# A change to a kernel

A Trainium2 kernel in raw Bass. Each change is traced through the code before it is run; then its result is given, and at the end why.

## The inputs

From the reference program:

~~~python
D_MODEL = 1024
BATCH = 1
SEQ = 1024
DEPTH = 1
N_MIXERS = 2
N_SB_LAYERS = (DEPTH + N_MIXERS - 1) // N_MIXERS
N_NSA_LAYERS = DEPTH // N_MIXERS
N_HEADS = 16
HEAD_DIM = 64
MIX_WIDTH = N_HEADS * HEAD_DIM
N_KV_HEADS = 4
GROUP = N_HEADS // N_KV_HEADS
SB_IN = 3 * MIX_WIDTH
NSA_IN = MIX_WIDTH + 6 * N_KV_HEADS * HEAD_DIM + 3 * N_HEADS
D_FF = ((8 * D_MODEL + 2) // 3 + 255) // 256 * 256
PLE_DIM = 256
Q_BLOCK = 128
REL_BUCKETS = 32
REL_MAX_DIST = 128
CMP_LEN = 32
CMP_STRIDE = 16
CMP_HIDDEN = 256
SEL_LEN = 64
SEL_TOPK = 16
WINDOW = 512
FORCED_SCORE = 100.0
EPS = 1e-6
_first_inputs = first_inputs
_narrow_inputs = first_inputs
EXPAND = 2
D_INNER = EXPAND * D_MODEL
D_CONV = D_INNER // 2
D_RET = D_INNER - D_CONV
RET_HEADS = 4
RET_QK_DIM = 256
RET_V_DIM = D_RET // RET_HEADS
CONV_WIDTH = 31
CHUNK = 128
ROPE_BASE = 10000.0
NORM_EPS = 1e-6
N_IN = 3 * D_CONV + 2 * RET_HEADS * RET_QK_DIM + 2 * D_RET
_first_inputs_2 = second_inputs
CHUNK_3 = 64
def setup_inputs(seed=0):
    out = dict(first_inputs(seed))
    for name, value in second_inputs(seed + 1).items():
        if name != "x":
            out[name + "_2"] = value
    for name, value in third_inputs(seed + 2).items():
        if name != "x":
            out[name + "_3"] = value
    return out
def setup_inputs(seed=0):
    import zlib
    import numpy as np
    out = dict(_drawn_inputs(seed))
    spreads = {}
    factors = {'conv_b_3': 2.71, 'ple_norm_w_3': 4.004}
    for name, (base, spread) in spreads.items():
        noise = np.random.default_rng([zlib.crc32(name.encode()), seed]).standard_normal(out[name].shape)
        drawn = base * np.exp(spread * noise) if base else spread * noise
        out[name] = __import__('jax').numpy.asarray(drawn.astype(out[name].dtype))
    for name, factor in factors.items():
        out[name] = (out[name] * factor).astype(out[name].dtype)
    return out
~~~

## The kernel

This version passes the check below. Parts that the changes do not touch are left out, as marked.

~~~python
from contextlib import ExitStack
import numpy as np
import concourse.bass as bass
from concourse import mybir
P = 128
D = 1024
KT = D // P
T = 1024
HALF = T // 2
F32 = mybir.dt.float32
F32R = mybir.dt.float32r
ACT = mybir.ActivationFunctionType
# ... lines 13 to 19 left out
EXP_AND_LN = 6
CONV_TAPS = 31
RET_HEADS, RET_DIM = 4, 256
CHUNKS = T // P
# ... lines 24 to 28 left out
S5_PAIRS = S5_GROUPS // 2
# ... lines 30 to 32 left out
SSD_HEADS, SSD_P, SSD_GROUPS, SSD_N = 16, 64, 4, 128
SSD_TAPS = 4
XBC_FIRST = 6
PHASES = [
    ("attn", 1, 4 * PAIRS, 128),
# ... lines 38 to 45 stand in the diff
PANEL0, UNIT0 = {}, {}
_p = _u = 0
for _name, _n, _dp, _du in PHASES:
    PANEL0[_name], UNIT0[_name] = _p, _u
# ... lines 50 to 58 left out
ATTN_COST = {"q": 4, "k": 4, "v": 4, "out": 1, "half": 0.5}
PAIR_LAG = 2
FIRST_FREED = [3, 4]
def pair_unit(m, th, paired=True):
# ... lines 63 to 66 left out
def attention_order():
# ... lines 68 to 83 left out
    for j, (within, names) in ATTN_FILL.items():
        keys = [key for name in names for key in project(name)]
        total, done, slot = sum(ATTN_COST[k] for k, _, _ in keys), 0, 0
        for s in range(16):
            fills[8 * j + s // 2, s % 2] = []
        for key in keys:
            slot = min(int(done * 2 * within / total), 2 * within - 1)
# ... lines 91 to 103 left out
TURN_UNIT, TURN_PANEL, TURN_FREED = {}, {}, []
# ... lines 105 to 108 left out
TAPS_STEP = 4
# ... lines 110 to 115 stand in the diff
    "ffn_first": [2, 4, 6, 8],
# ... lines 117 to 119 left out
    "ret": RET_FREED,
# ... lines 121 to 127 stand in the diff
    ("norm_mix", 8), ("norm_ffn", 8), ("norm_ple", 8), ("final_norm", 8),
# ... lines 129 to 139 left out
MATS = ["ones", "ident", "after", "upto", "masked"]
# ... lines 141 to 146 left out
for _i, (_name, _n) in enumerate(NORMS):
# ... lines 148 to 165 left out
def units(name, i=None):
    return Count(i, UNITS[name], UNIT0[name])
def panels(name, i=None):
    return Count(i, PANELS[name], PANEL0[name])
def build(nc, ins, out, last=None):
# ... lines 171 to 174 left out
    ctx = ExitStack()
    with ctx:
        sems = {}
        def S(name):
            if name not in sems:
                sems[name] = ctx.enter_context(nc.semaphore(name))
            return sems[name]
        def sb(name, shape, dt=F32, stack=ctx):
# ... lines 183 to 189 stand in the diff
        raw = sb("raw", [P, 2, KT, P])
        wh = sb("wh", [P, 2, KT, P], F32R)
        wl = sb("wl", [P, 2, KT, P], F32R)
# ... lines 193 to 197 left out
        with ExitStack() as st:
            identr = sb("identr", [P, P], F32R, st)
            maskr = sb("maskr", [P, P], F32R, st)
        dt = sb("dt", [P, CHUNKS, SSD_HEADS])
        da = sb("da", [P, CHUNKS, SSD_HEADS])
# ... lines 203 to 206 left out
        dtmp = sb("dtmp", [P, CHUNKS, SSD_HEADS])
        expA = sb("expA", [P, SSD_HEADS])
# ... lines 209 to 212 left out
        dec = sb("dec", [P, 3, CHUNKS, SSD_HEADS])
        s5c = sb("s5c", [P, 12, S5_PAIRS])
        s5p = sb("s5p", [P, 2, S5_TAU + 1, S5_PAIRS])
        M = {name: mats[:, i, :] for i, name in enumerate(MATS)}
        def col(name, i, n=1):
            return cols[:, COLS[name][0] + i:COLS[name][0] + i + n]
# ... lines 219 to 283 left out
        with ExitStack() as st:
            spill = sb("spill", [P, 2, T], F32, st)
            xc = sb("xc", [P, 2, T + SSD_TAPS - 1], F32, st)
# ... lines 287 to 292 stand in the diff
            b0 = sb("b0", [P, 2, 4, S5_H], F32, st)
# ... lines 294 to 297 left out
        with ExitStack() as st:
# ... lines 299 to 302 left out
            xd = sb("xd", [P, D], F32, st)
# ... lines 304 to 309 stand in the diff
            yd = sb("yd", [P, D], F32, st)
            gz = sb("gz", [P, D], F32, st)
            sq2 = sb("sq2", [P, D], F32, st)
        with ExitStack() as st:
# ... lines 314 to 324 left out
        spills = dram("spills", [3 * KT + 16, P, T])
        y_spill = dram("y_spill", [D, S5_TAU, S5_BLOCKS])
        h_spill = dram("h_spill", [P, KT, T])
# ... lines 328 to 333 left out
        for th, i in ret_steps:
# ... lines 335 to 352 left out
        def width(g):
# ... lines 354 to 360 left out
        def xbc_unit(e):
            return units("xbc_first") + 2 * e if e < XBC_FIRST else units("xbc") + 2 * (e - XBC_FIRST)
        def xbc_panel(e):
            return panels("xbc_first") + e if e < XBC_FIRST else panels("xbc") + (e - XBC_FIRST)
# ... lines 365 to 374 left out
        def evicted(eng, unit):
            eng.wait_ge(S(f"bank_free{unit.b % 2}"), unit.half(1))
        def produced(eng, unit):
            eng.wait_ge(S("unit_done"), unit.value(1))
        def all_evicted(eng, name):
            for b in range(2):
                eng.wait_ge(S(f"bank_free{b}"), (UNIT0[name] + TURNS[name] * UNITS[name]) // 2)
        @block.sync
        def _(sp):
            for s in range(2):
                sp.dma_start(raw[:, s].rearrange("p k n -> p (k n)"), wstream[s]).then_inc(S(f"panel_in{s}"), 16)
            def stream(first, last):
                with sp.Fori(first // 2, last // 2) as i:
                    for s in range(2):
                        sp.wait_ge(S("panel_split"), i * 2 + s - 1)
                        sp.dma_start(raw[:, s].rearrange("p k n -> p (k n)"), wstream[i * 2 + s]).then_inc(
                            S(f"panel_in{s}"), 16)
            def stream_one(q):
                sp.wait_ge(S("panel_split"), q - 1)
                sp.dma_start(raw[:, q % 2].rearrange("p k n -> p (k n)"), wstream[q]).then_inc(
# ... lines 395 to 397 left out
            else:
                q0 = PANEL0["s5_u"] + 4
                stream(2, q0)
                sp.wait_ge(S("norm_low"), SPLIT0["second_final"] + 2 * KT)
# ... lines 402 to 406 left out
                for q in range(q0, q1 + 6):
                    if q == q1:
                        for m in range(2):
                            sp.wait_ge(S(f"spilled{m}"), 4 * 16)
                    for tau in {q1: [0], q1 + 1: [1, 2], q1 + 2: [3, 4], q1 + 3: [5, 6], q1 + 4: [7]}.get(q, []):
# ... lines 412 to 429 stand in the diff
        def _(pool):
            nc.gpsimd.memset(eps[:, :], EPS).then_inc(S("eps"), 1)
            def split(panel, freed):
                slot = panel.b % 2
                pool.wait_ge(S(f"panel_in{slot}"), panel.half(1) * 16)
                if freed is not None:
                    pool.wait_ge(S("unit_done"), freed.value())
                nc.gpsimd.tensor_copy(wh[:, slot], raw[:, slot]).then_inc(S("panel_high"), 1)
                pool.wait_ge(S("panel_high"), panel.value(1))
# ... lines 439 to 475 left out
        def _(pe):
            def mm3(o, lh, ll, rh, rl, start, stop):
                nc.tensor.matmul(o, lh, rh, start=start, stop=False)
                nc.tensor.matmul(o, lh, rl, start=False, stop=False)
                return nc.tensor.matmul(o, ll, rh, start=False, stop=stop)
            def bank_free(unit):
                if unit.i is not None or unit.b >= 2:
                    pe.wait_ge(S(f"bank_free{unit.b % 2}"), unit.half())
            def split_done(panel):
                pe.wait_ge(S("panel_split"), panel.value(1))
            def tile(unit, slot, slabs, rhs, between=None, split=None):
                for th in range(2):
# ... lines 488 to 496 left out
                    mm.then_inc(S("unit_done"), 1)
            def tile_x(unit, panel, high=xh, low=xl, between=None, split=None):
                split_done(panel)
                tile(unit, panel.b % 2, range(KT), [(high[:, k, :], low[:, k, :]) for k in range(KT)], between, split)
            def first_pair(unit, panel, norm):
                split_done(panel + 1)
                slots = [(panel.b + m) % 2 for m in range(2)]
                for th in range(2):
                    t = slice(th * HALF, (th + 1) * HALF)
                    for step in range(KT + PAIR_LAG):
                        if step < KT:
                            pe.wait_ge(S("norm_low"), SPLIT0[norm] + th * KT + step + 1)
                        for m in range(2):
                            k = step - PAIR_LAG * m
                            if not 0 <= k < KT:
                                continue
                            if k == 0:
                                bank_free(unit + pair_unit(m, th))
                            mm = mm3(banks[m][:, :], wh[:, slots[m], k, :], wl[:, slots[m], k, :], xh[:, k, t],
# ... lines 516 to 532 stand in the diff
                    pe.wait_ge(S("w1_ready"), n)
                for c in range(2):
                    for p in range(4):
                        mm = nc.tensor.transpose(banks[2 + c][:, p * P:(p + 1) * P], pb[:, c, p, :, :], M["ident"])
# ... lines 537 to 568 left out
            def s5_outputs(n):
                pe.wait_ge(S("pc_ready"), n + 1)
                if n:
                    pe.wait_ge(S("s5_added"), n)
                else:
                    pe.wait_ge(S("s5_stored"), KT)
                for q in range(8):
                    rows = slice(q % 2 * S5_N, (q % 2 + 1) * S5_N)
                    for c in range(2):
                        mm = nc.tensor.matmul(banks[4 + q % 2][:, q // 2 * P + 1:(q // 2 + 1) * P],
                                              pb[rows, c, q // 2, :, :], s5[rows, c, 4 * n + q // 2, 0:S5_BLOCKS - 1],
                                              start=c == 0, stop=c == 1, skip_group_check=True)
                mm.then_inc(S("s5_carried"), 1)
            def norm_sum(name, k):
# ... lines 583 to 586 left out
                ones = M["ones"][:, 0:1]
# ... lines 588 to 634 left out
            def attn_project(key):
                kind, i, u = key
                unit, panel = a_unit(key), a_panel(key)
# ... lines 638 to 654 left out
                else:
# ... lines 656 to 661 left out
                    for m, s in enumerate(of):
                        slot = (panel.b + n // 4) % 2 if kind == "out" else panel.b % 2
# ... lines 664 to 717 left out
                mm.then_inc(S("value_done"), 1)
# ... lines 719 to 725 stand in the diff
                turn_weights(g, 0)
# ... lines 727 to 738 left out
            if "ffn_first" in run:
# ... lines 740 to 750 left out
                with pe.Fori(0, TURNS["ffn"]) as i:
                    unit, panel = units("ffn", i), panels("ffn", i)
# ... lines 753 to 782 left out
            def gate(name, split, norm):
                for p in range(KT):
                    tile_x(units(name) + 2 * p, panels(name) + p, split=split if p == 0 else None,
                           between=(lambda: norm_sum(norm, p - 2)) if p >= 2 else None)
# ... lines 787 to 800 left out
            def ret_v(hd, half):
                unit, panel = ret_unit("v", hd), ret_panel("v", hd)
# ... lines 803 to 852 left out
                        mm = nc.tensor.matmul(banks[2 + th][:, :], M["ones"], ot[:, m, th * HALF:(th + 1) * HALF],
                                              start=m == 0, stop=m == 1)
# ... lines 855 to 860 left out
                        mm = nc.tensor.matmul(banks[4][:, c:c + 1], qr[:, m, c * P:(c + 1) * P], M["ones"][:, 0:1],
                                              start=m == 0 and c == 0, stop=m == 1, skip_group_check=True)
# ... lines 863 to 878 left out
            def hidden_and_out(name, high, low, sem, norm, in_high=xh, in_low=xl, split=None):
                for kind, i in TURN_ORDER:
                    unit, panel = turn_unit(name, kind, i), panels(name) + TURN_PANEL[kind, i]
# ... lines 882 to 894 left out
                    nc.tensor.matmul(banks[2 + th][:, :], M["ones"], acc[:, th * HALF:(th + 1) * HALF],
                                     start=True, stop=True).then_inc(S("mean_sum"), 1)
# ... lines 897 to 904 left out
            if "s5_u" in run:
                plain("s5_u", "second_final", paired=True)
# ... lines 907 to 931 stand in the diff
                    mm = nc.tensor.transpose(banks[q // 4][:, q % 4 * P:(q % 4 + 1) * P], f[:, c % 2, q, :], M["ident"])
# ... lines 933 to 937 left out
                    mm = nc.tensor.transpose(banks[6][:, q * P:(q + 1) * P], f[:, c % 2, 8 + q, :], M["ident"])
# ... lines 939 to 944 left out
            def ssd_decays(c):
                pe.wait_ge(S("mt_ready"), c + 1)
                for q in range(4):
# ... lines 948 to 951 left out
                    nc.tensor.matmul(banks[seg_banks[q]][:, :], M["after"],
                                     mt[:, 4 * q:4 * q + 4, :].rearrange("p h t -> p (h t)"),
                                     start=True, stop=True).then_inc(S("seg_done"), 1)
# ... lines 955 to 989 left out
            def ssd_spread(c):
                pe.wait_ge(S("rs_inv"), c + 1)
                for g in range(SSD_GROUPS):
                    mm = nc.tensor.matmul(banks[1][:, g * P:(g + 1) * P], rv[:, 1, g:g + 1].broadcast_to([P, P]),
# ... lines 994 to 1000 stand in the diff
                ssd_decays(0)
                ssd_turn_b(0)
                for c in range(CHUNKS):
# ... lines 1004 to 1017 left out
                pe.wait_ge(S("ssd_low"), CHUNKS)
# ... lines 1019 to 1026 left out
        def _(act):
            A = nc.scalar.activation
            def load_functions(table_set):
                act.add_instruction(mybir.InstLoadActFuncSet(
                    name=nc.get_next_instruction_name(), act_func_set_id=table_set, engine=act.engine,
                    ins=[], outs=[]))
# ... lines 1033 to 1072 left out
            def attn_take(key):
# ... lines 1074 to 1076 left out
                if kind == "q":
# ... lines 1078 to 1081 left out
                    A(qT[:, i % 2, u * HALF:(u + 1) * HALF], banks[b][:, :], ACT.Copy, scale=HEAD_DIM ** -0.5
                      ).then_inc(S(f"bank_free{b}"), 1)
                else:
# ... lines 1085 to 1087 left out
                    A(vtok[:, i % 2, 2 * u:2 * u + 2, :], banks[u % 2][:, :].rearrange("p (c n) -> p c n", n=2 * P),
                      ACT.Copy).then_inc(S(f"bank_free{u % 2}"), 1)
# ... lines 1090 to 1095 left out
            for m in range(2):
                A(cf[:, :, m], col("c_2", 0, KT), ACT.Silu).then_inc(S("c_ready"), 1)
# ... lines 1098 to 1104 stand in the diff
                norm_square("mix", k)
            norm_root("mix")
# ... lines 1107 to 1120 left out
            def take_turned(g, c):
# ... lines 1122 to 1126 left out
                for a in range(2):
                    n = parts_before(g, c) + a
                    act.wait_ge(S("at_full"), n + 1)
                    A(at_[:, a, c * HALF:c * HALF + w], banks[6 + n % 2][:, :w], ACT.Copy).then_inc(S("at_ready"), 1)
# ... lines 1131 to 1133 left out
            A(s5c[:, 3, :], s5c[:, 2, :], ACT.Exp).then_inc(S("s5_act"), 1)
# ... lines 1135 to 1358 left out
            def spill_tile(unit, m, th, u, func, permuted):
                produced(act, unit + u)
                bank = (unit + u).b % 2
# ... lines 1362 to 1366 left out
                A(o, b, func).then_inc(S(f"bank_free{bank}"), 1)
            def spill_tiles(name, first, func, permuted=False, paired=False):
                for i in turns(act, 4):
# ... lines 1370 to 1375 left out
                    for m in range(2):
                        before = first // 2 + n if isinstance(n, int) else n + first // 2
                        if not (isinstance(n, int) and before == 0):
                            act.wait_ge(S(f"spilled{m}"), before * 16)
                        if not together:
                            for th in range(2):
                                spill_tile(unit, m, th, 2 * m + th, func, permuted)
# ... lines 1383 to 1394 stand in the diff
                        act.wait_ge(S("w3_in"), n * 128)
# ... lines 1396 to 1402 left out
                    else:
                        act.wait_ge(S("zeroed"), 2)
# ... lines 1405 to 1407 left out
                    for c in range(2):
                        mm = A(w1[:, n % 2, c], banks[2 + c][:, :].rearrange("p (q n) -> p q n", n=P), ACT.Copy)
                    mm.then_inc(S("w1_ready"), 1)
# ... lines 1411 to 1417 stand in the diff
                    mm.then_inc(S("s5_stored"), 1)
# ... lines 1419 to 1424 left out
                def silu(e):
                    act.wait_ge(S("xo_ready"), e + 1)
                    A(spill[:, e % 2, :], spill[:, e % 2, :], ACT.Silu).then_inc(S("xs_ready"), 1)
                    act.wait_ge(S("xs_ready"), e + 1)
# ... lines 1429 to 1434 stand in the diff
                    for th in range(2):
# ... lines 1436 to 1447 stand in the diff
                    for th in range(2):
                        produced(act, unit + th)
                        A(spill[:, m, th * HALF:(th + 1) * HALF], banks[th][:, :], ACT.Silu
                          ).then_inc(S(f"bank_free{th}"), 1)
                        if th == 0 and p < KT:
                            s5_kernel(p)
                    for th in range(2):
                        evicted(act, unit + th)
# ... lines 1456 to 1485 stand in the diff
                    act.wait_ge(S("yd_ready"), c)
                    act.wait_ge(S("xe_ready"), c)
                for q in range(2):
                    mm = A(xt[:, q * 512:(q + 1) * 512], banks[q][:, :], ACT.Copy)
                mm.then_inc(S("xt_ready"), 1)
# ... lines 1491 to 1496 stand in the diff
                    act.wait_ge(S("seg_done"), 4 * c + q + 1)
                    A(lt[:, 4 * q:4 * q + 4, :], banks[seg_banks[q]][:, :].rearrange("p (h t) -> p h t", t=P),
                      ACT.Exp).then_inc(S("lt_ready"), 1)
            def ssd_take_b(c):
# ... lines 1501 to 1503 left out
                A(bt[:, :], banks[6][:, :], ACT.Copy).then_inc(S("bt_ready"), 1)
# ... lines 1505 to 1515 left out
            def ssd_high(c):
                act.wait_ge(S("gn_ready"), c + 1)
# ... lines 1518 to 1526 stand in the diff
                    if c:
                        ssd_high(c - 1)
                    if c + 1 < CHUNKS:
# ... lines 1530 to 1538 left out
            if "glu" in run:
                act.wait_ge(S("ssd_low"), CHUNKS)
# ... lines 1541 to 1545 left out
                for k in range(KT):
# ... lines 1547 to 1555 left out
                    A(y5h[:, k, :], yg[:, k % 2, :], ACT.Copy).then_inc(S("yg_high"), 1)
# ... lines 1557 to 1594 left out
        def _(dve):
            V = nc.vector
            steps_done = 0
            def link(ins):
                nonlocal steps_done
                steps_done += 1
                ins.then_inc(S("vector_step"), 1)
                dve.wait_ge(S("vector_step"), steps_done)
# ... lines 1603 to 1631 left out
            def norm_split(name, gain, mode="split", src=h, taken={}):
                hn, n0 = nb["hn"], SPLIT0[name]
                spread = 2 * INV0[name]
                def scale(i):
# ... lines 1636 to 1972 left out
                        V.tensor_tensor(pt[:, s % 2, c0:c0 + P], banks[4 + s % 2][:, c0:c0 + P], M["upto"], ALU.mult
                                        ).then_inc(S("p_diag"), 1)
# ... lines 1975 to 2055 left out
            if "s5_u" in run:
# ... lines 2057 to 2088 left out
                def s5_product(n):
                    if n:
                        dve.wait_ge(S("s5_carried"), n)
                    complex_product(link, (pb[:, 0], pb[:, 1]), over_tau([bc[:, n, 2], bc[:, n, 3]]), powers(n, 1),
                                    tmp5, conj=True, last=S("pc_ready"))
                def s5_add(n):
                    dve.wait_ge(S("s5_carried"), n + 1)
                    for par in range(2):
                        y = u5[:, 8 * n + par:8 * n + 8:2, 1:]
# ... lines 2098 to 2109 stand in the diff
                    link(TT(new[:, 0], new[:, 0], t2[:, 1], ALU.subtract))
# ... lines 2111 to 2121 stand in the diff
                while m < S5_RUN:
                    last_ = [s5q[:, c, :, m - 1:m].broadcast_to([P, S5_PAIRS, m]) for c in range(2)]
                    tmp = [t[:, 0:S5_PAIRS * m].rearrange("p (q j) -> p q j", j=m) for t in flat5]
                    complex_product(link, [s5q[:, c, :, m:2 * m] for c in range(2)],
                                    [s5q[:, c, :, 0:m] for c in range(2)], last_, tmp)
                    m *= 2
                dve.wait_ge(S("bc_in"), 16)
# ... lines 2129 to 2146 stand in the diff
                for n in range(KT):
                    if n + 1 < KT:
                        s5_kernel(n + 1)
                    if n:
# ... lines 2151 to 2156 stand in the diff
                    next_run(g)
                for e in range(XBC_FIRST, 16):
                    xbc_taps(e)
                    if e < XBC_FIRST + 2:
                        for g in range(2):
                            next_run(4 + 2 * (e - XBC_FIRST) + g)
                    if e in S5_ADD_AFTER:
# ... lines 2164 to 2183 stand in the diff
                return t[:, 8 * q:8 * q + 8].unsqueeze(2).broadcast_to([P, 8, SSD_P])
# ... lines 2185 to 2215 left out
            def ssd_output(c):
# ... lines 2217 to 2229 left out
                V.tensor_tensor(ys[:, :], ys[:, :], yd[:, :], ALU.add).then_inc(S("ys_ready"), 1)
            def ssd_state(c):
# ... lines 2232 to 2235 left out
                for q in range(2):
                    y = state[:, q * 512:(q + 1) * 512]
                    mm = V.tensor_tensor(y, y, banks[6 + q][:, :], ALU.add)
                mm.then_inc(S("state_ready"), 1)
            gz8 = gz[:, :].rearrange("p (k t) -> p k t", t=P)
# ... lines 2241 to 2246 stand in the diff
                    mm = V.tensor_tensor(gz[:, q * 512:(q + 1) * 512], zf[:, c % 2, 4 * q:4 * q + 4, :].rearrange(
# ... lines 2248 to 2263 left out
            def ssd_low(c):
                t = slice(c * P, (c + 1) * P)
                dve.wait_ge(S("ssd_high"), c + 1)
                V.tensor_tensor(xl[:, :, t], gz8, xh[:, :, t].bitcast(F32), ALU.subtract).then_inc(S("ssd_low"), 1)
            if "ssd_out" in run:
# ... lines 2269 to 2276 left out
                for c in range(CHUNKS):
# ... lines 2278 to 2291 left out
                    if c + 1 < CHUNKS:
                        ssd_decay_x(c + 1)
                        ssd_direct(c + 1)
# ... lines 2295 to 2301 stand in the diff
                        produced(dve, units("ssd_out") + (2 * k + th))
                        TT(h[:, k, t], banks[th][:, :], h[:, k, t], ALU.add).then_inc(S(f"bank_free{th}"), 1)
# ... lines 2304 to 2343 left out
def lay_out(a):
    def tiles(w):
        k, n = w.shape
        return w.reshape(k // P, P, n // P, P).transpose(2, 1, 0, 3)
# ... lines 2348 to 2356 left out
    stream = []
# ... lines 2358 to 2380 left out
    for kind, hd in RET_ORDER:
        parts = {"qk": (3, 4), "v": (5,), "out": ()}[kind]
        stream += [w2[part * KT + 2 * hd + m] for part in parts for m in range(2)]
        if kind == "out":
            stream += list(o2[4 + hd])
    pw = tiles(a["conv_pw_2"][0])
    for kind, c in TURN_ORDER:
# ... lines 2388 to 2397 stand in the diff
        stream += [glu[2 * c], glu[2 * c + 1]] if kind == "in" else list(o3[c])
    stream += list(out_pairs(a["w_ple_proj_3"][0])[0])
    stream += list(tiles(a["w_ple_gate_3"][0]))
    stream = np.stack(stream).reshape(len(stream), P, KT * P)
# ... lines 2402 to 2435 left out
    for hd in range(RET_HEADS):
# ... lines 2437 to 2456 left out
~~~

## The check

Each version is built for the chip and then run in the instruction-level simulator with its race detector on. The run must end, and the outputs must be finite and agree with the reference within bounds. A version can fail by a data race, a semaphore race, a deadlock, NaN or inf, wrong values, a read of memory that it has not written, or a refusal by the build. The simulator fills memory that was never written with NaN and refuses most reads of bytes that still belong to an earlier tile.

## Change 1, to the kernel above

~~~diff
--- before.py
+++ after.py
@@ -38,8 +38,8 @@
     ("ffn_first", 1, 4, 8), ("ffn", (FF_CHUNKS - 1) // 2, 12, 48), ("ffn_last", 1, 2, 16),
     ("side1", 1, 2, 16), ("gate1", 4, 2, 4),
     ("conv", KT, 4, 8), ("ret", 1, 8 * RET_HEADS, 28 * RET_HEADS), ("pw", 1, 16, 80),
-    ("s5_u", 4, 2, 4), ("xbc_first", XBC_FIRST // 2, 2, 4), ("s5_z", 4, 2, 4), ("ssd_z", 4, 2, 4),
-    ("xbc", 8 - XBC_FIRST // 2, 2, 4), ("dt", 1, 2, 2),
+    ("s5_u", 4, 2, 4), ("xbc_first", XBC_FIRST // 2, 2, 4), ("s5_z", 4, 2, 4), ("ssd_z", 3, 2, 4),
+    ("dt", 1, 2, 2), ("xbc", 8 - XBC_FIRST // 2, 2, 4), ("z_last", 1, 2, 4),
     ("ssd_out", 4, 2, 4), ("glu", 1, 16, 80),
     ("side3", 1, 2, 16), ("gate3", 4, 2, 4),
 ]
@@ -110,6 +110,7 @@
 CONV_LOADS = [2, 4, 0, 6]
 CONV_DONE = [2 * (n + 1) for n in range(KT)]
 S5_OUT_AFTER = {n + 7: n for n in range(8)}
+DT_TURN, DT_SOFT, DT_DECAY, DEC_SUM = 10, 12, 13, 14
 S5_ADD_AFTER = {e + 1: n for e, n in S5_OUT_AFTER.items()}
 PANEL_UNITS = {
     "attn": ATTN_FREED,
@@ -121,7 +122,7 @@
     "pw": TURN_FREED, "glu": TURN_FREED,
     "dt": [2, 2],
 }
-for _name in ("gate1", "s5_u", "xbc_first", "s5_z", "ssd_z", "xbc", "ssd_out", "gate3"):
+for _name in ("gate1", "s5_u", "xbc_first", "s5_z", "ssd_z", "xbc", "z_last", "ssd_out", "gate3"):
     PANEL_UNITS[_name] = [2, 4]
 COLS, _c = {}, 0
 for _name, _n in [
@@ -183,7 +184,10 @@
             return stack.enter_context(nc.sbuf_tensor(name, shape, dt))
         def dram(name, shape):
             return nc.dram_tensor(name, shape, F32, kind="Internal").ap()
-        banks = [ctx.enter_context(nc.psum_tensor(f"bank{b}", [P, 512], F32)) for b in range(8)]
+        banks = [ctx.enter_context(nc.psum_tensor(f"bank{b}", [P, 512], F32)) for b in range(2)]
+        with ExitStack() as st:
+            scan_a, scan_t1, scan_t2 = [st.enter_context(nc.psum_tensor(f"scan{n}", [P, 2 * 512], F32)) for n in range(3)]
+        banks += [ctx.enter_context(nc.psum_tensor(f"bank{b}", [P, 512], F32)) for b in range(2, 8)]
         h = sb("h", [P, KT, T])
         xh = sb("xh", [P, KT, T], F32R)
         xl = sb("xl", [P, KT, T], F32R)
@@ -287,6 +291,7 @@
             s5t = sb("s5t", [P, 2, 4, S5_TAU, S5_H], F32, st)
             pb = sb("pb", [P, 2, 4, S5_TAU, S5_H], F32, st)
             w1 = sb("w1", [P, 2, 2, 4, P], F32, st)
+            dt_rows = w1[0:SSD_HEADS, 0, :, :, :].rearrange("p c q n -> p (c q n)")
             w3 = sb("w3", [P, 2, 8, S5_TAU, S5_H], F32, st)
             s5q = sb("s5q", [P, 2, S5_PAIRS, S5_RUN], F32, st)
             gm = sb("gm", [P, 8, S5_H], F32, st)
@@ -304,6 +309,7 @@
             xe = sb("xe", [P, D], F32, st)
             mt = sb("mt", [P, SSD_HEADS, P], F32, st)
             lt = sb("lt", [P, SSD_HEADS, P], F32, st)
+            z_tiles = lt[:, :, :].rearrange("p (m h) t -> p m (h t)", m=2)
             sm = sb("sm", [P, SSD_GROUPS, P], F32, st)
             state = sb("state", [P, D], F32, st)
             ys = sb("ys", [P, D], F32, st)
@@ -412,18 +418,20 @@
                         sp.dma_start(u5[tau * S5_H:(tau + 1) * S5_H, :, :], u_channels[:, :, tau, :]
                                      ).then_inc(S("u5_in"), 16)
                     stream_one(q)
-                q2 = PANEL0["ssd_out"] + 4
+                q2 = PANEL0["ssd_out"] + 2
                 stream(q1 + 6, q2)
-                for m in range(2):
-                    sp.wait_ge(S(f"spilled{m}"), 16 * (12 + KT))
                 for c in range(CHUNKS):
+                    for m in range(2 if c == 0 else 0):
+                        sp.wait_ge(S(f"spilled{m}"), 16 * 19)
                     if c >= 2:
                         sp.wait_ge(S("gz_ready"), c - 1)
                     t = slice(c * P, (c + 1) * P)
                     sp.dma_start(f[:, c % 2], spills[3 * KT:3 * KT + 16, :, t].rearrange("k p t -> p k t")
                                  ).then_inc(S(f"f_in{c % 2}"), 16)
+                    for m in range(2 if c == 0 else 0):
+                        sp.wait_ge(S(f"spilled{m}"), 16 * 20)
                     sp.dma_start(zf[:, c % 2], spills[2 * KT:3 * KT, :, t].rearrange("k p t -> p k t")
-                                 ).then_inc(S(f"f_in{c % 2}"), 16)
+                                 ).then_inc(S(f"z_in{c % 2}"), 16)
                 stream(q2, n_panels)
             sp.wait_ge(S("stored"), 128)
         @block.gpsimd
@@ -516,17 +524,6 @@
                                      xl[:, k, t], k == 0, k == KT - 1)
                             if k == KT - 1:
                                 mm.then_inc(S("unit_done"), 1)
-            def tile_tokens(unit, panel, width=P, per_bank=4):
-                split_done(panel)
-                slot = panel.b % 2
-                for th in range(2):
-                    bank_free(unit + th)
-                    for q in range(4):
-                        t = slice((4 * th + q) * P, (4 * th + q + 1) * P)
-                        for k in range(KT):
-                            mm = mm3(banks[th][:, q * width:(q + 1) * width], xh[:, k, t], xl[:, k, t],
-                                     wh[:, slot, k, :width], wl[:, slot, k, :width], k == 0, k == KT - 1)
-                    mm.then_inc(S("unit_done"), 1)
             def s5_kernel(n):
                 pe.wait_ge(S("pb_ready"), n + 1)
                 if n:
@@ -719,7 +716,7 @@
             first_pair(units("attn"), panels("attn"), "mix")
             for key in ATTN_START[4:]:
                 attn_project(key)
-            pe.wait_ge(S("maskr_ready"), 1)
+            pe.wait_ge(S("c_ready"), 4)
             for g in range(2):
                 scores(g, 0)
             for g in range(STEPS):
@@ -907,25 +904,49 @@
                 for e in range(XBC_FIRST):
                     tile_x(xbc_unit(e), xbc_panel(e))
                 pe.wait_ge(S("h_kept"), 4 * KT)
-                for p in range(16):
+                for p in range(14):
                     name, m = ("s5_z", p) if p < 8 else ("ssd_z", p - 8)
                     tile_x(units(name) + 2 * m, panels(name) + m,
                            between=(lambda: s5_kernel(p)) if p < KT else None)
                     if 0 <= p - 1 < KT:
                         s5_inputs(p - 1)
+                split_done(panels("dt"))
+                for th in range(2):
+                    bank_free(units("dt") + th)
+                    t = slice(th * HALF, (th + 1) * HALF)
+                    for k in range(KT):
+                        slot = PANEL0["dt"] % 2
+                        mm = mm3(banks[th][0:SSD_HEADS, :], wh[:, slot, k, 0:SSD_HEADS], wl[:, slot, k, 0:SSD_HEADS],
+                                 xh[:, k, t], xl[:, k, t], k == 0, k == KT - 1)
+                    mm.then_inc(S("unit_done"), 1)
+                def dt_turn():
+                    for th in range(2):
+                        evicted(pe, units("dt") + th)
+                    for c in range(CHUNKS):
+                        mm = nc.tensor.transpose(banks[2][:, c * SSD_HEADS:(c + 1) * SSD_HEADS],
+                                                 dt_rows[:, c * P:(c + 1) * P], M["ident"][0:SSD_HEADS, 0:SSD_HEADS])
+                    mm.then_inc(S("dt_step"), 1)
+                def dec_sum():
+                    pe.wait_ge(S("da_ready"), 1)
+                    for r, name in enumerate(("upto", "after", "ones")):
+                        mm = nc.tensor.matmul(banks[3][:, r * P:(r + 1) * P], M[name],
+                                              da[:, :, :].rearrange("p c h -> p (c h)"), start=True, stop=True)
+                    mm.then_inc(S("dec_sum"), 1)
+                def within_xbc(e):
+                    n = S5_OUT_AFTER.get(e - 2)
+                    if n is not None:
+                        s5_outputs(n)
+                    if e == DT_TURN:
+                        dt_turn()
+                    if e == DEC_SUM:
+                        dec_sum()
                 for e in range(XBC_FIRST, 16):
-                    n = S5_OUT_AFTER.get(e - 2)
-                    tile_x(xbc_unit(e), xbc_panel(e),
-                           between=(lambda: s5_outputs(n)) if n is not None else None)
+                    tile_x(xbc_unit(e), xbc_panel(e), between=lambda: within_xbc(e))
                 s5_outputs(S5_OUT_AFTER[14])
-                tile_tokens(units("dt"), panels("dt"), SSD_HEADS)
-                pe.wait_ge(S("da_ready"), 1)
-                for r, name in enumerate(("upto", "after", "ones")):
-                    mm = nc.tensor.matmul(banks[2][:, r * P:(r + 1) * P], M[name],
-                                          da[:, :, :].rearrange("p c h -> p (c h)"), start=True, stop=True)
-                mm.then_inc(S("dec_sum"), 1)
+                for m in range(2):
+                    tile_x(units("z_last") + 2 * m, panels("z_last") + m)
             def ssd_turn_x(c):
-                pe.wait_ge(S(f"f_in{c % 2}"), (c // 2 + 1) * 32)
+                pe.wait_ge(S(f"f_in{c % 2}"), (c // 2 + 1) * 16)
                 if c:
                     pe.wait_ge(S("gn_ready"), c - 1)
                 for q in range(8):
@@ -994,7 +1015,7 @@
                                           M["ident"], start=True, stop=True)
                 mm.then_inc(S("rs_spread"), 1)
             if "ssd_out" in run:
-                all_evicted(pe, "dt")
+                all_evicted(pe, "z_last")
                 pe.wait_ge(S("dec_ready"), 1)
                 ssd_turn_x(0)
                 ssd_scores(0)
@@ -1098,7 +1119,7 @@
             act.wait_ge(S("c_ready"), 2)
             A(ch[:, :, :], cf[:, :, :], ACT.Copy).then_inc(S("c_ready"), 1)
             A(identr[:, :], M["ident"], ACT.Copy)
-            A(maskr[:, :], M["masked"], ACT.Copy).then_inc(S("maskr_ready"), 1)
+            A(maskr[:, :], M["masked"], ACT.Copy).then_inc(S("c_ready"), 1)
             act.wait_ge(S("eps"), 1)
             for k in range(KT):
                 act.wait_ge(S(f"pair_in{k // 2}"), 16)
@@ -1383,12 +1404,19 @@
                         for th in range(2):
                             evicted(act, unit + pair_unit(m, th, together))
                         act.dma_start(spills[n * 2 + (first + m)], spill[:, m, :]).then_inc(S(f"spilled{m}"), 16)
+            def ssd_steps(c):
+                act.wait_ge(S("da_ready"), 1)
+                if c:
+                    act.wait_ge(S("seg_done"), 4 * c)
+                for hd in range(SSD_HEADS):
+                    mm = A(mt[:, hd, :], M["upto"], ACT.Copy, scale=da[:, c, hd:hd + 1])
+                mm.then_inc(S("mt_ready"), 1)
             if "s5_u" in run:
                 norm_highs("second_final", taken={
                     PAIR_TAKEN[m]: lambda m=m: spill_tile(units("s5_u"), m, 0, m, ACT.Copy, True) for m in range(2)})
                 spill_tiles("s5_u", 0, ACT.Copy, True, True)
                 act.wait_ge(S("h_kept"), 4 * KT)
-                act.dma_start(h_spill[:, :, :], h[:, :, :]).then_inc(S("h_saved"), 16)
+                act.dma_start(h_spill[:, :, :], h[:, :, :]).then_inc(S("h_moved"), 16)
                 def s5_kernel(n):
                     act.wait_ge(S("gm_done"), n + 1)
                     if n:
@@ -1411,7 +1439,7 @@
                 def s5_inputs(n):
                     act.wait_ge(S("s5_in"), n + 1)
                     if n == 0:
-                        act.wait_ge(S("h_saved"), 16)
+                        act.wait_ge(S("h_moved"), 16)
                     for c in range(2):
                         mm = A(s5[:, c, 4 * n:4 * n + 4, :], banks[4 + c][:, :].rearrange("p (q b) -> p q b", b=P),
                                ACT.Copy)
@@ -1429,6 +1457,14 @@
                     act.dma_start(spills[3 * KT + e], spill[:, e % 2, :]).then_inc(S(f"spilled{e % 2}"), 16)
                     if e in S5_ADD_AFTER:
                         y_store(S5_ADD_AFTER[e])
+                def first_tap(e):
+                    if e == 0:
+                        act.wait_ge(S("zeroed"), 3)
+                    for th in range(2):
+                        evicted(act, xbc_unit(e) + th)
+                    act.wait_ge(S(f"spilled{e % 2}"), ((4 if e < XBC_FIRST else 11) + e // 2) * 16)
+                    A(spill[:, e % 2, :], xc[:, e % 2, 0:T], ACT.Identity, bias=col("conv_b_3", e),
+                      scale=col("conv_w_3", e * SSD_TAPS)).then_inc(S("x_first"), 1)
                 def take_xbc(e):
                     if e >= 2:
                         act.wait_ge(S("xo_ready"), e - 1)
@@ -1436,12 +1472,13 @@
                         produced(act, xbc_unit(e) + th)
                         A(xc[:, e % 2, SSD_TAPS - 1 + th * HALF:SSD_TAPS - 1 + (th + 1) * HALF], banks[th][:, :],
                           ACT.Copy).then_inc(S(f"bank_free{th}"), 1)
+                    first_tap(e)
                     if e != 0 and e != XBC_FIRST:
                         silu(e - 1)
                 for e in range(XBC_FIRST):
                     take_xbc(e)
                 silu(XBC_FIRST - 1)
-                for p in range(16):
+                for p in range(14):
                     unit = units("s5_z") + 2 * p
                     m = p % 2
                     act.wait_ge(S(f"spilled{m}"), (4 + XBC_FIRST // 2 + p // 2) * 16)
@@ -1456,30 +1493,41 @@
                     act.dma_start(spills[KT + p], spill[:, m, :]).then_inc(S(f"spilled{m}"), 16)
                     if 0 <= p - 1 < KT:
                         s5_inputs(p - 1)
+                for th in range(2):
+                    produced(act, units("dt") + th)
+                    A(dt_rows[:, th * HALF:(th + 1) * HALF], banks[th][0:SSD_HEADS, :], ACT.Copy
+                      ).then_inc(S(f"bank_free{th}"), 1)
+                def softplus():
+                    act.wait_ge(S("dt_step"), 2)
+                    A(dtmp[:, :, :], dt[:, :, :], ACT.Abs).then_inc(S("dt_step"), 1)
+                    load_functions(EXP_AND_LN)
+                    act.wait_ge(S("dt_step"), 3)
+                    A(dtmp[:, :, :], dtmp[:, :, :], ACT.Exp, scale=-1.0).then_inc(S("dt_step"), 1)
+                    act.wait_ge(S("dt_step"), 4)
+                    A(dtmp[:, :, :], dtmp[:, :, :], ACT.Ln, bias=1.0).then_inc(S("dt_step"), 1)
+                    A(expA[:, :], col("A_log_3", 0, 16), ACT.Exp).then_inc(S("dt_step"), 1)
                 for e in range(XBC_FIRST, 16):
                     take_xbc(e)
+                    if e == DT_SOFT:
+                        softplus()
                 silu(15)
-                act.wait_ge(S("s5_carried"), KT)
-                act.dma_start(h[:, :, :], h_spill[:, :, :]).then_inc(S("h_back"), 16)
-                for b in range(2):
-                    evicted(act, units("dt") + b)
-                A(dtmp[:, :, :], dt[:, :, :], ACT.Abs).then_inc(S("dt_act"), 1)
+                act.wait_ge(S("pc_ready"), KT)
+                for m in range(2):
+                    unit = units("z_last") + 2 * m
+                    for th in range(2):
+                        produced(act, unit + th)
+                        A(z_tiles[:, m, th * HALF:(th + 1) * HALF], banks[th][:, :], ACT.Silu
+                          ).then_inc(S(f"bank_free{th}"), 1)
+                    for th in range(2):
+                        evicted(act, unit + th)
+                    act.wait_ge(S(f"spilled{m}"), 16 * 19)
+                    act.dma_start(spills[KT + 14 + m], z_tiles[:, m, :]).then_inc(S(f"spilled{m}"), 16)
+                    if m == 0:
+                        ssd_steps(0)
                 load_functions(EXP_AND_LN)
-                act.wait_ge(S("dt_act"), 1)
-                A(dtmp[:, :, :], dtmp[:, :, :], ACT.Exp, scale=-1.0).then_inc(S("dt_act"), 1)
-                act.wait_ge(S("dt_act"), 2)
-                A(dtmp[:, :, :], dtmp[:, :, :], ACT.Ln, bias=1.0).then_inc(S("dt_act"), 1)
-                A(expA[:, :], col("A_log_3", 0, 16), ACT.Exp).then_inc(S("dt_act"), 1)
                 act.wait_ge(S("dec_sum"), 1)
-                A(dec[:, :, :, :].rearrange("p r c h -> p (r c h)"), banks[2][:, 0:3 * P], ACT.Exp
+                A(dec[:, :, :, :].rearrange("p r c h -> p (r c h)"), banks[3][:, 0:3 * P], ACT.Exp
                   ).then_inc(S("dec_ready"), 1)
-            def ssd_steps(c):
-                act.wait_ge(S("da_ready"), 1)
-                if c:
-                    act.wait_ge(S("seg_done"), 4 * c)
-                for hd in range(SSD_HEADS):
-                    mm = A(mt[:, hd, :], M["upto"], ACT.Copy, scale=da[:, c, hd:hd + 1])
-                mm.then_inc(S("mt_ready"), 1)
             def ssd_take_x(c):
                 act.wait_ge(S("x_turned"), c + 1)
                 if c:
@@ -1491,6 +1539,8 @@
             def ssd_exp(c):
                 if c == 0:
                     act.wait_ge(S("y_stored"), KT * S5_TAU * 16)
+                    for m in range(2):
+                        act.wait_ge(S(f"spilled{m}"), 16 * 20)
                 else:
                     act.wait_ge(S("intra_done"), c)
                 for q in range(4):
@@ -1518,9 +1568,10 @@
                 A(xh[:, :, c * P:(c + 1) * P], gz[:, :].rearrange("p (k t) -> p k t", t=P), ACT.Copy
                   ).then_inc(S("ssd_high"), 1)
             if "ssd_out" in run:
-                ssd_steps(0)
                 ssd_take_x(0)
                 ssd_exp(0)
+                act.wait_ge(S("s5_carried"), KT)
+                act.dma_start(h[:, :, :], h_spill[:, :, :]).then_inc(S("h_moved"), 16)
                 ssd_take_b(0)
                 ssd_steps(1)
                 for c in range(CHUNKS):
@@ -2098,12 +2149,11 @@
                         mm = TT(y, y, banks[4 + par][:, :].rearrange("p (g b) -> p g b", b=P)[:, :, 1:], ALU.add)
                     mm.then_inc(S("s5_added"), 1)
                 runs = s5.rearrange("p c q (g j) -> p c q g j", j=S5_RUN)
-                pb_flat = pb[:, :, :, :, :].rearrange("p c q a h -> p (c q a h)")
-                s5t_flat = s5t[:, :, :, :, :].rearrange("p c q a h -> p (c q a h)")
+                powers_a = scan_a[:, :].rearrange("p (c q j) -> p c q j", c=2, q=S5_PAIRS)
                 def advance(new, old, a, shape):
                     size = 2 * S5_PAIRS * shape[-1]
                     t1, t2 = [t[:, 0:size].rearrange("p (c q n) -> p c q n", c=2, q=S5_PAIRS)
-                              for t in (pb_flat, s5t_flat)]
+                              for t in (scan_t1, scan_t2)]
                     link(TT(t1, a[0], old, ALU.mult))
                     link(TT(t2, a[1], old, ALU.mult))
                     link(TT(new, new, t1, ALU.add))
@@ -2111,11 +2161,11 @@
                     link(TT(new[:, 1], new[:, 1], t2[:, 0], ALU.add))
                 def within_run(j):
                     shape = [P, 2, S5_PAIRS, S5_RUNS]
-                    a = [s5q[:, c, :, 0:1].unsqueeze(1).broadcast_to(shape) for c in range(2)]
+                    a = [powers_a[:, c, :, 0:1].unsqueeze(1).broadcast_to(shape) for c in range(2)]
                     advance(runs[:, :, :, :, j], runs[:, :, :, :, j - 1], a, shape)
                 def next_run(g):
                     shape = [P, 2, S5_PAIRS, S5_RUN]
-                    a = [s5q[:, c].unsqueeze(1).broadcast_to(shape) for c in range(2)]
+                    a = [powers_a[:, c].unsqueeze(1).broadcast_to(shape) for c in range(2)]
                     advance(runs[:, :, :, g, :], runs[:, :, :, g - 1, S5_RUN - 1:S5_RUN].broadcast_to(shape), a, shape)
                 link(V.tensor_copy(s5q[:, :, :, 0], s5p[:, :, S5_TAU, :]))
                 m = 1
@@ -2129,18 +2179,22 @@
                 s5_kernel(0)
                 def xbc_taps(e):
                     m = e % 2
-                    for th in range(2):
-                        evicted(dve, xbc_unit(e) + th)
-                    dve.wait_ge(S(f"spilled{m}"), ((4 if e < XBC_FIRST else 12) + e // 2) * 16)
-                    for k in range(SSD_TAPS):
+                    dve.wait_ge(S("x_first"), e + 1)
+                    for k in range(1, SSD_TAPS):
                         w = col("conv_w_3", e * SSD_TAPS + k)
                         o, a_in = spill[:, m, :], xc[:, m, k:k + T]
-                        if k == 0:
-                            V.tensor_scalar(o, a_in, w, col("conv_b_3", e), ALU.mult, ALU.add).then_inc(S("x_step"), 1)
-                            continue
-                        dve.wait_ge(S("x_step"), 3 * e + k)
+                        if k > 1:
+                            dve.wait_ge(S("x_step"), 2 * e + k - 1)
                         V.scalar_tensor_tensor(o, a_in, w, o, ALU.mult, ALU.add).then_inc(
                             S("x_step" if k < SSD_TAPS - 1 else "xo_ready"), 1)
+                def step_widths():
+                    dve.wait_ge(S("dt_step"), 6)
+                    V.scalar_tensor_tensor(dt[:, :, :], dt[:, :, :], 0.0, dtmp[:, :, :], ALU.max, ALU.add
+                                           ).then_inc(S("dt_step"), 1)
+                    dve.wait_ge(S("dt_step"), 7)
+                    V.scalar_tensor_tensor(da[:, :, :], dt[:, :, :], -1.0,
+                                           expA[:, :].unsqueeze(1).broadcast_to([P, CHUNKS, SSD_HEADS]), ALU.mult,
+                                           ALU.mult).then_inc(S("da_ready"), 1)
                 dve.wait_ge(S("zeroed"), 3)
                 for e in range(XBC_FIRST):
                     xbc_taps(e)
@@ -2151,6 +2205,7 @@
                         s5_local(n - 1)
                 s5_local(KT - 1)
                 dve.wait_ge(S("s5_stored"), KT)
+                link(V.tensor_copy(powers_a, s5q[:, :, :, :]))
                 for j in range(1, S5_RUN):
                     within_run(j)
                 for g in range(1, 4):
@@ -2164,20 +2219,13 @@
                         s5_add(S5_ADD_AFTER[e])
                     if e in S5_OUT_AFTER:
                         s5_product(S5_OUT_AFTER[e])
-                for b in range(2):
-                    produced(dve, units("dt") + b)
-                    V.tensor_tensor(dt[:, 4 * b:4 * b + 4, :],
-                                    banks[b][:, 0:64].rearrange("p (c h) -> p c h", h=SSD_HEADS),
-                                    col("dt_bias_3", 0, 16).unsqueeze(1).broadcast_to([P, 4, SSD_HEADS]), ALU.add
-                                    ).then_inc(S(f"bank_free{b}"), 1)
-                dve.wait_ge(S("dt_act"), 4)
-                V.scalar_tensor_tensor(dt[:, :, :], dt[:, :, :], 0.0, dtmp[:, :, :], ALU.max, ALU.add
-                                       ).then_inc(S("dt_ready"), 1)
-                dve.wait_ge(S("dt_ready"), 1)
-                V.scalar_tensor_tensor(da[:, :, :], dt[:, :, :], -1.0,
-                                       expA[:, :].unsqueeze(1).broadcast_to([P, CHUNKS, SSD_HEADS]), ALU.mult,
-                                       ALU.mult).then_inc(S("da_ready"), 1)
-                dve.wait_ge(S("da_ready"), 1)
+                    if e == DT_TURN:
+                        dve.wait_ge(S("dt_step"), 1)
+                        V.tensor_tensor(dt[:, :, :], banks[2][:, 0:P].rearrange("p (c h) -> p c h", h=SSD_HEADS),
+                                        col("dt_bias_3", 0, 16).unsqueeze(1).broadcast_to([P, CHUNKS, SSD_HEADS]), ALU.add
+                                        ).then_inc(S("dt_step"), 1)
+                    if e == DT_DECAY:
+                        step_widths()
             def heads(t, q):
                 return t[:, q * 512:(q + 1) * 512].rearrange("p (h d) -> p h d", d=SSD_P)
             def per_head(t, q):
@@ -2241,6 +2289,7 @@
             gz4 = gz[:, :].rearrange("p (g m t) -> p g m t", g=SSD_GROUPS, t=P)
             def ssd_gate(c):
                 dve.wait_ge(S("y_turned"), c + 1)
+                dve.wait_ge(S(f"z_in{c % 2}"), (c // 2 + 1) * 16)
                 if c:
                     dve.wait_ge(S("ssd_low"), c)
                 for q in range(2):
@@ -2295,7 +2344,7 @@
                 ssd_scale(CHUNKS - 1)
                 ssd_low(CHUNKS - 1)
             if "glu" in run:
-                dve.wait_ge(S("h_back"), 16)
+                dve.wait_ge(S("h_moved"), 32)
                 for k in range(KT):
                     for th in range(2):
                         t = slice(th * HALF, (th + 1) * HALF)
@@ -2388,10 +2437,10 @@
         stream += [pw[2 * c], pw[2 * c + 1]] if kind == "in" else list(o2[c])
     w3 = a["w_in_3"][0]
     wide = list(tiles(w3[:, :5 * D]))
-    stream += wide[:KT] + wide[3 * KT:3 * KT + XBC_FIRST] + wide[KT:3 * KT] + wide[3 * KT + XBC_FIRST:]
     wdt = np.zeros((D, 2 * P), np.float32)
     wdt[:, :SSD_HEADS] = w3[:, 5 * D:]
-    stream += list(tiles(wdt))
+    stream += wide[:KT] + wide[3 * KT:3 * KT + XBC_FIRST] + wide[KT:3 * KT - 2] + list(tiles(wdt))
+    stream += wide[3 * KT + XBC_FIRST:] + wide[3 * KT - 2:3 * KT]
     stream += list(tiles(a["w_out_3"][0][D:]))
     glu, o3 = tiles(a["s5_w_glu_3"]  [0]), out_pairs(a["w_out_3"][0][:D])
     for kind, c in TURN_ORDER:
~~~

### Trace

1. Hunks in order.
 - PHASES: `ssd_z` drops to 3 turns, `dt` moves before `xbc`, and `z_last` is new. `DT_TURN, DT_SOFT, DT_DECAY, DEC_SUM = 10, 12, 13, 14`. `PANEL_UNITS` gains `z_last`.
 - PSUM: `scan_a`, `scan_t1`, `scan_t2` are opened, closed and overlaid by banks 2 to 7.
 - `dt_rows` views `w1`; `z_tiles` views `lt`.
 - SP: `q2` changes, `f` waits for 19 spills, `zf` for 20, on the new `z_in`.
 - PE: `tile_tokens` goes; a 16-row dt product, `dt_turn`, an earlier `dec_sum` and `z_last` tiles arrive.
 - ACT: `maskr_ready` folds into `c_ready`; `h_saved` and `h_back` into `h_moved`; `first_tap`, `softplus`, an early `ssd_steps(0)`; the h reload is later.
 - DVE: the scan works in PSUM, taps start at k=1, dt work sits inside the xbc loop.
 - `lay_out`: the stream is reordered.

2. Stream against phases. The stream is 8 `s5_u`, 6 `xbc_first`, `wide[KT:3*KT-2]` = 14, two dt panels, 10 xbc, 2 z. PHASES gives 8, 6, 8+6, 2, 10, 2. They agree, and every count is even, so slot parity holds. `units("s5_z") + 2 * p` reaches p=13, unit 26 of 16+12. The pool's phase loop is left out.

3. Scan banks. With `S5_PAIRS` 32 and runs 0 to 7 (`next_run(4 + 2 * (e - XBC_FIRST) + g)` ends at 7), a run is 16 long, so powers take 2·32·16 = 1024 words, exactly `2 * 512`. `scan_a` lies on banks 2 and 3, `scan_t1` on 4 and 5, `scan_t2` on 6 and 7.
 Does any Vector op take two PSUM inputs, the second of which reads as zeros by the Trainium skill's PSUM page? `TT(t1, a[0], old)`: `a` PSUM, `old` in `s5`, SBUF. `TT(new, new, t1)`: only `t1` PSUM. `t2[:, 1]` likewise. One each; output may be PSUM, and the dtype is fp32.

4. Who else holds those banks? Before: `dve.wait_ge(S("s5_stored"), KT)` means ACT has evicted banks 4 and 5 for n=7, whose matmuls needed `w1`, evicted from banks 2 and 3. Banks 6 and 7 are not in printed lines of this stage except `s5_local`, which precedes on DVE. After: the first PE write to 4 and 5 is `s5_outputs(0)`, inside tile e=9, behind `pc_ready` 1. `s5_product(0)` runs on DVE at e=7 after `next_run(6)` and `next_run(7)`, whose steps are linked. Bank 2 is written by `dt_turn` at e=10, after `s5_outputs(1)` in the same `within_xbc`, hence behind `pc_ready` 2. Ordered. Tiles meanwhile use banks 0 and 1 only.

5. `dt_rows`. `w1[0:16, 0]` is [16,2,4,128], flattened to 1024. ACT writes it after `produced(act, units("dt") + th)`; the PE issued `s5_inputs(6)`, last reader of slot 0, earlier, and the skill says matmuls complete in program order. `dt_turn` waits `evicted(pe, ...)`. The transpose of [16,128] with a [16,16] identity gives [128,16] at column `c * 16`, the (c h) order DVE reads. The product's output is [16,512] with 16 stationary columns: legal.

6. `dt_step` chain: PE 1; DVE waits 1, gives 2; ACT waits 2, gives 3; waits 3, gives 4; waits 4, gives 5; expA gives 6; DVE waits 6, gives 7, waits 7. No wait can be met by another increment: only one chain is live, and 6 needs both last ACT steps.
 Cycle? DVE at e=10 needs `s5_carried` 3, issued in PE tile 11, which needs ACT only through e=10. ACT's `softplus` after `take_xbc(12)` waits for DVE's e=10. DVE's e=13 waits for ACT's e=12 and for `s5_carried` 6, from tile 14, where `s5_outputs(5)` is called before `dec_sum`, which waits `da_ready`. No cycle.

7. Taps. ACT writes `spill[:, e % 2]` after `spilled` reaches: e=0, 4; e=5, 6; e=6, 11+3=14 (4+3+7); e=15, 18. Counts match. `xc` reads follow `evicted`. The left pad is covered by `zeroed` 3 at e=0. DVE waits `x_first` e+1; `x_step` is two per e: k=2 waits 2e+1, k=3 waits 2e+2. `take_xbc(e)` reuses `xc` after `xo_ready` e-1. Good. `bias` and `scale` as [P,1] operands are what ACTIVATE accepts.

8. `z_last` and f. Spills end at 19 after xbc and 20 after `z_last`. `spills[KT + 14 + m]` are rows 22 and 23, the tail of `spills[2*KT:3*KT]`; `zf` waits for 20 on both. `f` is the xbc rows, complete at 19. `ssd_turn_x` waits 16 per chunk on `f_in`, `ssd_gate` on `z_in`. Any wait on `f_in` in left-out lines cannot be checked.
 `q2`: panel S+1 needs split S-1, free of ssd_out, so f loads are not blocked; later panels load after the chunks, and the PE's ssd_out tiles wait `ssd_low` first.

9. Overlay: `lt` and `mt` share SBUF with the S5 stack if closed stacks are reused. Is lt still someone's when `z_tiles` is written? Old code wrote `lt` only after `y_stored`; new code writes it after `pc_ready` KT. From printed sizes the S5 stack is spill 8192, xc 8216, s5t 4096, pb 4096, w1 8192, w3 8192, s5q 4096, gm 512, b0 512: 46104, then lines 294 to 297. The second stack's lines 299 to 302 are left out; with f 16384, zf 8192, xt 4096 and bt 2048 assumed, xd and xe put `mt` at 38912 and `lt` at 47104 to 55296. That would cover w3, s5q, gm, b0 and what follows, such as `bc`, whose last reader is `s5_product(7)`: the wait on `pc_ready` closes exactly that. Whether `u5`, read by the y stores, reaches below 55296 is left out. The old `mt` write had no `y_stored` wait, so `u5` is not immediately after b0. This stays the open risk.

10. `lt` reuse: `ssd_exp(0)` waits `spilled` 20, so the spill DMA has read it. `ssd_steps(0)` writes `mt` after `da_ready` and `pc_ready` KT.

11. `zf` may lie on pb; 20 spills follow z_last tiles, issued after `s5_outputs(7)` on PE, so pb's last read is over.

12. `h_moved`: 16 at save, second DMA only after ACT's own wait for 16 and `s5_carried` KT; DVE waits 32. `c_ready`: cf gives 2, ch 3, maskr 4, all ACT in order; whether a left-out DVE line also increments it cannot be seen.

13. `dec_sum` writes bank 3, and ACT reads `banks[3]`; PE's ssd waits `dec_ready`. The second `load_functions` restores Exp after the Silu of z_last; Silu loads are inserted by the build, as the skill says one precedes each activation needing it.

14. Weighing: no fault follows from printed lines. The riskiest new access is the `z_tiles` write into `lt`, held by `act.wait_ge(S("pc_ready"), KT)`; a data race there is the likeliest alternative, then a semaphore race on `c_ready`. The forecast is a pass.

Verdict before the run: it passes the check (chance of passing: 68 in 100).

### Result

The version passed the check. It also gave the right result on a Trainium2 chip.

## Why change 1 passed

A near version failed with a semaphore race:

~~~text
SemaphoreRace: Activation (I-20287) increments semaphore 105:spilled0 from 304 to 320 and is not ordered after SP (I-141)'s wait for it >= 304, which can be met by Activation (I-20257) (incremented it to 304) and also by this update: on hardware the wait may pass after either.
~~~

From that version to this one:

~~~diff
--- before.py
+++ after.py
@@ -1521,4 +1521,5 @@
                     for th in range(2):
                         evicted(act, unit + th)
+                    act.wait_ge(S(f"spilled{m}"), 16 * 19)
                     act.dma_start(spills[KT + 14 + m], z_tiles[:, m, :]).then_inc(S(f"spilled{m}"), 16)
                     if m == 0:
~~~

The tightest place is SP's new intermediate wait. Before the `f` loads the old code waited for `16 * (12 + KT)` = 320, the final count. Now `sp.wait_ge(S(f"spilled{m}"), 16 * 19)` releases the `f` load at 304, while ACT later takes the same semaphore to 320 through `spills[KT + 14 + m]`.

Each increment of 16 by these 128-partition spills is sixteen separate engine completions. The Trainium skill's DMA page warns that, with two transfers in flight on one semaphore, the later one's early completions can fill the earlier one's count. `evicted(act, unit + th)` orders the `z_tiles` write, not the preceding spill.

`act.wait_ge(S(f"spilled{m}"), 16 * 19)` before the DMA closes it: the last transfer is issued only after 304 has been reached by the earlier ones alone. Without that line the message names the case: I-20287 raises `spilled0` from 304 to 320, and SP's I-141 wait for 304 can be met by I-20257 or by it. I-20257 is likely the spill of e=14, the last even xbc tile; the message gives no source line. The deciding rule comes from the message, and the page agrees.

The trace in hindsight. The forecast was right, but no step tested the place that decides it. Step 8 counts "19 after xbc and 20 after `z_last`" without asking whether the last transfer could meet the wait for 304, and never quotes ACT's wait.

Step 9 is false: `lt` at 47104 to 55296 "would cover w3, s5q, gm, b0". Its own sum ends b0 at 46104, below 47104; `mt`, 38912 to 47104, covers those and the tail of w3. The offsets rest on left-out lines, and the placing of `u5` is a guess from passing code; step 11 leans on the same layout. Step 4 names `s5_local` as a user of banks 6 and 7 in printed lines, but only its calls are printed, and they name no bank.

The pass settles in the simulator the doubts about `u5`, the left-out `f_in` waits and `c_ready`. Step 14's feared races did not occur.

To carry over. When a change adds a wait for an intermediate count of a DMA semaphore, check that the next DMA incrementing it is issued only after that count has been reached, since completions of two transfers in flight can mix.
